# A change to a kernel

A Trainium2 kernel in Tile. Each change is traced through the code before it is run; then its result is given, and at the end why.

## The inputs

From the reference program:

~~~python
D_MODEL = 1024
BATCH = 1
SEQ = 256
DEPTH = 2
D_MIX = D_MODEL
D_ATTN = D_MIX // 2
D_POOL = D_MIX - D_ATTN
N_HEADS = 8
HEAD_DIM = D_ATTN // N_HEADS
ROT_DIM = HEAD_DIM // 4
ROPE_THETA = 500000.0
MOBA_BLOCK = 256
MOBA_TOPK = 3
Q_CHUNK = 32
POOL_WINDOWS = (2, 4, 8, 16)
N_POOL_GROUPS = len(POOL_WINDOWS)
POOL_GROUP = D_POOL // N_POOL_GROUPS
D_IN = 3 * D_ATTN + D_POOL
N_EXPERTS = 16
N_EXPERT_GROUPS = 4
EXPERTS_PER_GROUP = N_EXPERTS // N_EXPERT_GROUPS
TOP_K = 2
D_EXPERT = 512
DEEPNORM_ALPHA = (2 * DEPTH) ** 0.25
DEEPNORM_BETA = (8 * DEPTH) ** -0.25
N_MOD = 6
LN_EPS = 1e-5
NEG_INF = -1e30
kernel_name = "hymba_moba_pool_grouped_moe_deepnorm"
_drawn_inputs = setup_inputs
def setup_inputs(seed: int = 0) -> dict:
    key = jax.random.key(seed)
    ks = jax.random.split(key, 20)
    f32 = jnp.float32
    nrm = lambda k, shape, s: jax.random.normal(k, shape, f32) * s
    x = jax.random.normal(ks[0], (BATCH, SEQ, D_MODEL), f32)
    c = jax.random.normal(ks[1], (BATCH, D_MODEL), f32)
    w_mod = nrm(ks[2], (DEPTH, D_MODEL, N_MOD * D_MODEL), 0.5 * D_MODEL ** -0.5)
    b_mod = nrm(ks[3], (DEPTH, N_MOD * D_MODEL), 0.02)
    w_in = nrm(ks[4], (DEPTH, D_MODEL, D_IN), D_MODEL ** -0.5)
    col_scale = jnp.concatenate([jnp.ones((2 * D_ATTN,), f32),
                                 jnp.full((D_ATTN,), DEEPNORM_BETA, f32),
                                 jnp.ones((D_POOL,), f32)])
    w_in = w_in * col_scale
    w_pool = nrm(ks[5], (DEPTH, N_POOL_GROUPS, POOL_GROUP, POOL_GROUP), POOL_GROUP ** -0.5 * DEEPNORM_BETA)
    pool_scale = 1.0 + nrm(ks[6], (DEPTH, D_POOL), 0.1)
    w_out = nrm(ks[7], (DEPTH, D_MIX, D_MODEL), D_MIX ** -0.5 * DEEPNORM_BETA)
    ln1_g = 1.0 + nrm(ks[8], (DEPTH, D_MODEL), 0.05)
    ln1_b = nrm(ks[9], (DEPTH, D_MODEL), 0.02)
    w_router = nrm(ks[10], (D_MODEL, N_EXPERTS), D_MODEL ** -0.5)
    router_bias = nrm(ks[11], (N_EXPERTS,), 0.01)
    w_gate = nrm(ks[12], (DEPTH, N_EXPERTS, D_MODEL, D_EXPERT), D_MODEL ** -0.5)
    w_up = nrm(ks[13], (DEPTH, N_EXPERTS, D_MODEL, D_EXPERT), D_MODEL ** -0.5)
    w_down = nrm(ks[14], (DEPTH, N_EXPERTS, D_EXPERT, D_MODEL), D_EXPERT ** -0.5 * DEEPNORM_BETA)
    ln2_g = 1.0 + nrm(ks[15], (DEPTH, D_MODEL), 0.05)
    ln2_b = nrm(ks[16], (DEPTH, D_MODEL), 0.02)
    return {"x": x, "c": c, "w_mod": w_mod, "b_mod": b_mod, "w_in": w_in,
            "w_pool": w_pool, "pool_scale": pool_scale, "w_out": w_out,
            "ln1_g": ln1_g, "ln1_b": ln1_b, "w_router": w_router,
            "router_bias": router_bias, "w_gate": w_gate, "w_up": w_up,
            "w_down": w_down, "ln2_g": ln2_g, "ln2_b": ln2_b}
def setup_inputs(seed=0):
    import zlib
    import numpy as np
    out = dict(_drawn_inputs(seed))
    spreads = {}
    factors = {'b_mod': 3.182, 'pool_scale': 6.646}
    for name, (base, spread) in spreads.items():
        noise = np.random.default_rng([zlib.crc32(name.encode()), seed]).standard_normal(out[name].shape)
        drawn = base * np.exp(spread * noise) if base else spread * noise
        out[name] = __import__('jax').numpy.asarray(drawn.astype(out[name].dtype))
    for name, factor in factors.items():
        out[name] = (out[name] * factor).astype(out[name].dtype)
    return out
~~~

## The kernel

This version passes the check below.

~~~python
import math
from contextlib import ExitStack
import concourse.bass as bass
import concourse.tile as tile
from concourse import mybir
from concourse._compat import with_exitstack
F = mybir.dt.float32
BF = mybir.dt.bfloat16
FR = mybir.dt.float32r
I32 = mybir.dt.int32
AF = mybir.ActivationFunctionType
OP = mybir.AluOpType
AX = mybir.AxisListType
D = 1024
S = 256
DEPTH = 2
NH = 8
DH = 64
NE = 16
DE = 512
CAP = 64
NPAIR = NE // 2
WINDOWS = (2, 4, 8, 16)
ALPHA = (2 * DEPTH) ** 0.25
EPS = 1e-5
NEG = -1e30
NS = 20
SCRATCH = 2048
OFF = 1000.0
class Stream:
    def __init__(self, nc, pool, limit):
        self.nc, self.pool, self.limit = nc, pool, limit
        self.items, self.tiles = [], {}
        self.issued = 0
        self.live = 0
    def add(self, key, src):
        self.items.append((key, src))
    def pump(self):
        while self.issued < len(self.items) and self.live < self.limit:
            key, src = self.items[self.issued]
            self.issued += 1
            if callable(src):
                src()
                continue
            t = self.pool.tile([128, 2048], F, name="wr")
            v = t[:, 0:src.shape[1] * src.shape[2]].rearrange("p (a b) -> p a b", a=src.shape[1])
            self.nc.sync.dma_start(v, src)
            self.tiles[key] = v
            self.live += 1
    def allow(self, limit):
        self.limit = limit
        self.pump()
    def get(self, key):
        return self.tiles[key]
    def free(self, key):
        del self.tiles[key]
        self.live -= 1
        self.pump()
@with_exitstack
def tile_trunk(ctx, tc, x, c, w_mod, b_mod, w_in, w_pool, pool_scale, w_out, ln1_g, ln1_b,
               w_router, router_bias, w_gate, w_up, w_down, ln2_g, ln2_b, rope_t, out):
    nc = tc.nc
    V, A, P, T = nc.vector, nc.scalar, nc.gpsimd, nc.tensor
    const = ctx.enter_context(tc.tile_pool(name="const", bufs=1))
    ring = ctx.enter_context(tc.tile_pool(name="ring", bufs=NS))
    big = ctx.enter_context(tc.tile_pool(name="big", bufs=1))
    s2p = ctx.enter_context(tc.tile_pool(name="s2p", bufs=7))
    prt = ctx.enter_context(tc.tile_pool(name="prt", bufs=1))
    s1p = ctx.enter_context(tc.tile_pool(name="s1p", bufs=3))
    tiny = ctx.enter_context(tc.tile_pool(name="tiny", bufs=2))
    psp = ctx.enter_context(tc.tile_pool(name="psp", bufs=8, space=bass.MemoryType.PSUM))
    ctx.enter_context(tc.manual_schedule())
    def ps():
        return psp.tile([128, 512], F, name="ps")
    def slot(dt=F):
        return ring.tile([128, 2048], dt, name="wr")
    def s2(n=512):
        return s2p.tile([128, 512], F, name="s2")[:, :n]
    st = Stream(nc, ring, 4)
    def add_mod(l, v):
        for q in range(4):
            st.add(("m", l, v, q), w_mod[l].rearrange("(p k) n -> p k n", k=8)
                   [:, 2 * q:2 * q + 2, v * D:(v + 1) * D])
    def add_in(l):
        w = w_in[l].rearrange("(k p) n -> p k n", p=128)
        for q in range(4):
            st.add(("in", l, "qk", q), w[:, 2 * q:2 * q + 2, 0:D])
        for i, nm in ((3, "p"), (2, "v")):
            for q in range(2):
                st.add(("in", l, nm, q), w[:, 4 * q:4 * q + 4, i * 512:(i + 1) * 512])
    def add_out(l):
        for q in (2, 3, 0, 1):
            st.add(("out", l, q), w_out[l].rearrange("(k p) n -> p k n", p=128)[:, 2 * q:2 * q + 2, :])
    def pieces(nm, i):
        last = i == NPAIR - 1
        if nm == "d":
            return [(0, 4, 0), (0, 2, 1), (2, 4, 1)] if last else [(0, 4, 0), (0, 4, 1)]
        return [(0, 4, 0), (4, 6, 0), (6, 8, 0)] if last and nm == "u" else [(0, 4, 0), (4, 8, 0)]
    def add_pair(l, i):
        for nm, w in (("g", w_gate), ("u", w_up), ("d", w_down)):
            for q, (k0, k1, n) in enumerate(pieces(nm, i)):
                for e in (2 * i, 2 * i + 1):
                    st.add((nm, l, e, q), w[l, e].rearrange("(p k) n -> p k n", p=128)[:, k0:k1, n * 512:(n + 1) * 512])
    xt = big.tile([128, 2, D], F, name="xt")
    wps = {}
    def load_wp(l):
        wps[l] = const.tile([128, 4, 128], F, name="wp", bufs=1)
        nc.sync.dma_start(wps[l], w_pool[l].rearrange("g c e -> c g e"))
    add_mod(0, 1)
    st.add("x", lambda: nc.sync.dma_start(xt, x[0].rearrange("(t p) d -> p t d", p=128)))
    add_mod(0, 0)
    for l in range(DEPTH):
        add_in(l)
        st.add(("wp", l), lambda l=l: load_wp(l))
        for v in (2, 4, 3):
            add_mod(l, v)
        add_out(l)
        add_mod(l, 5)
        if l + 1 < DEPTH:
            add_mod(l + 1, 1)
        for i in range(NPAIR):
            add_pair(l, i)
        if l + 1 < DEPTH:
            add_mod(l + 1, 0)
    cc = const.tile([128, 8], F, name="cc")
    nc.sync.dma_start(cc, c.rearrange("a (p k) -> (a p) k", k=8))
    st.pump()
    condT = const.tile([128, 8, 32], F, name="condT")
    P.memset(condT, 0.0)
    th = tiny.tile([128, 8], F, name="th")
    A.activation(th, cc, AF.Tanh, scale=0.5)
    V.tensor_scalar(th, th, 0.5, 0.5, op0=OP.mult, op1=OP.add)
    V.tensor_mul(condT[:, :, 0], th, cc)
    NV = DEPTH * 6
    first = slot()
    brow, zt = first[:, 0:D], first[:, D:D + 512]
    A.dma_start(brow[0:NV], b_mod.rearrange("l (v d) -> (l v) d", d=D))
    norms = (ln1_g, ln1_b, ln2_g, ln2_b)
    P.memset(zt[0:32], 0.0)
    for j, a in enumerate(norms):
        A.dma_start(zt[4 * j:4 * j + 4], a.rearrange("l (n d) -> (l n) d", n=2))
    for j, v in enumerate((2, 5)):
        A.dma_start(zt[16 + 4 * j:20 + 4 * j], b_mod[:, v * D:(v + 1) * D].rearrange("l (n d) -> l n d", n=2))
    psrow = const.tile([8, 128], F, name="psrow")
    A.dma_start(psrow, pool_scale.rearrange("l (g p) -> (l g) p", p=128))
    cs = const.tile([128, 2, 16], F, name="cs")
    A.dma_start(cs, rope_t)
    wr = const.tile([128, 8, 32], F, name="wr_")
    P.memset(wr, 0.0)
    A.dma_start(wr[:, :, 0:NE], w_router.rearrange("(p k) e -> p k e", k=8))
    rb = const.tile([128, NE], F, name="rb")
    A.dma_start(rb, bass.AP(tensor=router_bias.tensor, offset=router_bias.offset, ap=[[0, 128], [1, NE]]))
    st.allow(NS - 1)
    jp = const.tile([128, 128], I32, name="jp")
    P.iota(jp, pattern=[[1, 128]], base=0, channel_multiplier=-1)
    ident = const.tile([128, 128], F, name="ident")
    V.tensor_scalar(ident, jp, 0.0, None, op0=OP.is_equal)
    mhalf = const.tile([128, 1], F, name="mhalf")
    V.memset(mhalf, -0.5)
    mask = const.tile([128, 128], F, name="mask")
    V.tensor_scalar(mask, jp, 0.0, NEG, op0=OP.is_gt, op1=OP.mult)
    tri = const.tile([128, 128], BF, name="tri")
    V.tensor_scalar(tri, jp, 0.0, None, op0=OP.is_gt)
    ones = const.tile([128, 128], BF, name="ones")
    V.memset(ones, 1.0)
    onesf = const.tile([128, 1], F, name="onesf")
    V.memset(onesf, 1.0)
    slots = const.tile([128, 128], F, name="slots")
    P.iota(slots, pattern=[[1, 128]], base=-int(OFF), channel_multiplier=0, allow_small_or_imprecise_dtypes=True)
    selm = const.tile([128, 2], F, name="selm")
    V.tensor_add(selm, ident[:, 0:64:32], ident[:, 64:128:32])
    sel16 = const.tile([128, 32], F, name="sel16")
    V.reduce_sum(sel16, ident.rearrange("p (j e) -> p e j", e=32), axis=AX.X)
    before = const.tile([128, 4, 4], F, name="before")
    V.memset(before, 0.0)
    for i in range(1, 4):
        V.memset(before[:, i, 0:i], 1.0)
    firstw = const.tile([128, 4], F, name="firstw")
    for g in range(4):
        V.memset(firstw[:, g:g + 1], 4.0 - g)
    rcnt = const.tile([128, 4, 16], F, name="rcnt")
    P.iota(rcnt, pattern=[[0, 4], [1, 16]], base=1, channel_multiplier=0, allow_small_or_imprecise_dtypes=True)
    for g, w in enumerate(WINDOWS):
        V.tensor_scalar(rcnt[:, g], rcnt[:, g], float(w), None, op0=OP.min)
    V.reciprocal(rcnt, rcnt)
    pscol = const.tile([128, 8], F, name="pscol")
    bcol = const.tile([128, 2, 8, 16], F, name="bcol")
    rowz = const.tile([128, 512], BF, name="rowz")
    selz = const.tile([128, 32], BF, name="selz")
    def bias_cols():
        t_ = ps()
        T.transpose(t_[:, 0:8], psrow, ident[0:8, 0:8])
        A.copy(pscol, t_[:, 0:8])
        b = ps()
        bv = b[:, 0:256].rearrange("p (m k r) -> p m k r", m=2, k=8)
        for k in range(8):
            T.transpose(bv[:, 0, k, 0:NV], brow[0:NV, k * 128:(k + 1) * 128], ident[0:NV, 0:NV])
            T.transpose(bv[:, 1, k, 0:NV], brow[0:NV, k::8], ident[0:NV, 0:NV])
        A.copy(bcol[:, :, :, 0:NV], bv[:, :, :, 0:NV])
    def row_parts():
        z = ps()
        id3 = s2(96)
        V.tensor_copy(id3[0:32].rearrange("p (g r) -> p g r", g=3), ident[0:32, None, 0:32].to_broadcast([32, 3, 32]))
        T.matmul(z[0:96], id3[0:32], zt[0:32], start=True, stop=True)
        zr, zb = s2(), s2p.tile([128, 512], BF, name="s2")
        P.memset(rowz, 0.0)
        V.tensor_copy(zb[0:96], z[0:96])
        V.tensor_copy(rowz[0:32], zb[0:32])
        V.tensor_sub(zr[0:96], z[0:96], zb[0:96])
        V.tensor_copy(zb[0:96], zr[0:96])
        V.tensor_copy(rowz[32:64], zb[32:64])
        V.tensor_sub(zr[0:96], zr[0:96], zb[0:96])
        V.tensor_copy(rowz[64:96], zr[64:96])
        V.tensor_add(selz, ident[:, 0:32], ident[:, 32:64])
        V.tensor_add(selz, selz, ident[:, 64:96])
    colt = {}
    gb = {}
    macc = {}
    def mod_mm(l, v):
        acc = ps()
        for q in range(4):
            w = st.get(("m", l, v, q))
            for kk in range(2):
                for n in range(2):
                    j = 2 * kk + n
                    T.matmul(acc[32 * j:32 * j + 32, :], condT[:, 2 * q + kk, :], w[:, kk, n * 512:(n + 1) * 512],
                             start=(q == 0), stop=(q == 3))
            st.free(("m", l, v, q))
        macc[l, v] = acc
    def mod_fin(l, v):
        acc = macc.pop((l, v))
        part = prt.tile([128, 512], F, name="part")
        A.copy(part, acc)
        if v == 5:
            return lambda: spread(l, v, [(selm[:, n:n + 1], part) for n in range(2)])
        b = ps()
        for k in range(4):
            T.transpose(b[:, k * 128:(k + 1) * 128], part[:, k * 128:(k + 1) * 128], ident)
        col = const.tile([128, 8], F, name=f"col{v}", bufs=2)
        V.reduce_sum(col.rearrange("p (n k) -> p n k", n=2),
                     b.rearrange("p (k o n r) -> p n k o r", k=4, o=2, n=2)[:, :, :, :, 0], axis=AX.X)
        V.scalar_tensor_tensor(col, col, 1.0 if v == 1 else 0.0, bcol[:, 0, :, 6 * l + v], op0=OP.add, op1=OP.add)
        colt[l, v] = col
    def spread(l, v, parts):
        t = big.tile([128, D], F, name="gb")
        for n, (sel, src) in enumerate(parts):
            b = ps()
            r = 16 + 4 * (2, 5).index(v) + 2 * l + n
            T.matmul(b, sel.to_broadcast([128, 128]), src, start=True, stop=False)
            T.matmul(b, selz[:, r:r + 1].to_broadcast([128, 128]), rowz, start=False, stop=True)
            A.copy(t[:, n * 512:(n + 1) * 512], b)
        gb[l, v] = t
    def mod_dve(l, v, acc):
        for q in range(4):
            w = st.get(("m", l, v, q))
            for kk in range(2):
                k = 2 * q + kk
                if k == 0:
                    V.tensor_scalar(acc, w[:, kk], condT[:, k, 0:1], None, op0=OP.mult)
                else:
                    V.scalar_tensor_tensor(acc, w[:, kk], condT[:, k, 0:1], acc, op0=OP.mult, op1=OP.add)
            st.free(("m", l, v, q))
    def mod_dve_fin(l, v, acc):
        if v == 2:
            spread(l, v, [(onesf, acc[:, n * 512:(n + 1) * 512]) for n in range(2)])
            return
        col = const.tile([128, 8], F, name=f"col{v}", bufs=2)
        for h in range(2):
            b = ps()
            for k in range(4):
                T.transpose(b[:, k * 128:(k + 1) * 128], acc[:, 4 * h + k::8], ident)
            V.reduce_sum(col[:, 4 * h:4 * h + 4], b.rearrange("p (k r) -> p k r", k=4), axis=AX.X)
        V.scalar_tensor_tensor(col, col, 1.0 if v == 4 else 0.0, bcol[:, 1, :, 6 * l + v], op0=OP.add, op1=OP.add)
        colt[l, v] = col
    def stats(src):
        b = tiny.tile([128, 2, 6], F, name="bn")
        for h in range(2):
            V.bn_stats(b[:, h, :], src[:, h * 512:(h + 1) * 512])
        return stats_end(b)
    def stats_end(b):
        mv = tiny.tile([128, 2], F, name="mv")
        V.bn_aggr(mv, b)
        rs = tiny.tile([128, 1], F, name="rs")
        V.tensor_scalar_add(rs, mv[:, 1:2], EPS)
        P.tensor_tensor(rs, rs, mhalf, op=OP.pow)
        return mv, rs
    def plain(dst, src):
        mv, rs = stats(src)
        V.tensor_scalar(dst, src, mv[:, 0:1], rs, op0=OP.subtract, op1=OP.mult)
    def affine(dst, src, tmp, G, B, st_=None):
        mv, rs = st_ or stats(src)
        V.scalar_tensor_tensor(tmp, src, mv[:, 0:1], G, op0=OP.subtract, op1=OP.mult)
        V.scalar_tensor_tensor(dst, tmp, rs, B, op0=OP.mult, op1=OP.add)
    def norm_rows(l, j):
        w = slot()
        ts = [w[:, 0:D], w[:, D:2 * D]]
        for i, t in enumerate(ts):
            for n in range(2):
                r = 4 * (j + i) + 2 * l + n
                b = ps()
                T.matmul(b, selz[:, r:r + 1].to_broadcast([128, 128]), rowz, start=True, stop=True)
                A.copy(t[:, n * 512:(n + 1) * 512], b)
        return ts
    def enter(l, t, hT, xn):
        for h in range(2):
            b = ps()
            for k in range(4):
                kk = 4 * h + k
                T.transpose(b[:, k * 128:(k + 1) * 128], xn[:, t, kk * 128:(kk + 1) * 128], ident)
            for k in range(4):
                kk = 4 * h + k
                o, i = hT[:, kk, t * 128:(t + 1) * 128], b[:, k * 128:(k + 1) * 128]
                if h and t:
                    V.tensor_scalar(o, i, colt[l, 1][:, kk:kk + 1], colt[l, 0][:, kk:kk + 1], op0=OP.mult, op1=OP.add)
                else:
                    A.activation(o, i, AF.Identity, scale=colt[l, 1][:, kk:kk + 1], bias=colt[l, 0][:, kk:kk + 1])
    def mixer(l, hT, xn, ready):
        pq = [[ps(), ps()] for _ in range(2)]
        def qk_mm(t):
            for q in range(4):
                w = st.get(("in", l, "qk", q))
                for kk in range(2):
                    for n in range(2):
                        k = 2 * q + kk
                        T.matmul(pq[t][n], hT[:, k, t * 128:(t + 1) * 128], w[:, kk, n * 512:(n + 1) * 512],
                                 start=(k == 0), stop=(k == 7))
                if t:
                    st.free(("in", l, "qk", q))
        ready(0)
        qk_mm(0)
        ready(1)
        st.allow(NS - 6)
        qk = big.tile([128, 2, D], F, name="xn")
        for t in range(2):
            if t:
                qk_mm(1)
            A.activation(qk[:, t, 0:512], pq[t][0], AF.Copy, scale=DH ** -0.5)
            A.copy(qk[:, t, 512:1024], pq[t][1])
        acc2 = slot()
        acc = {2: acc2[:, 0:D], 4: acc2[:, D:2 * D]}
        mod_dve(l, 2, acc[2])
        if l:
            mod_dve(l, 4, acc[4])
        rope(qk)
        if not l:
            mod_dve(l, 4, acc[4])
        def fin_shift():
            mod_dve_fin(l, 2, acc[2])
            mod_dve_fin(l, 4, acc[4])
            acc[3] = slot()[:, 0:D]
        pp = [ps(), ps()]
        for q in range(2):
            w = st.get(("in", l, "p", q))
            for kk in range(4):
                k = 4 * q + kk
                for g in range(4):
                    T.matmul(pp[g // 2][:, (g % 2) * 256:(g % 2) * 256 + 256], w[:, kk, g * 128:(g + 1) * 128], hT[:, k, :],
                             start=(k == 0 and g % 2 == 0), stop=(k == 7), skip_group_check=True)
            st.free(("in", l, "p", q))
        zw = slot()
        pz = zw[:, 0:1088].rearrange("p (g s) -> p g s", g=4)
        SB = zw[:, 1088:1904].rearrange("p (g s) -> p g s", g=3)
        SA = slot()[:, 0:1088].rearrange("p (g s) -> p g s", g=4)
        P.memset(pz[:, :, 0:16], 0.0)
        for t in range(2):
            A.copy(pz[:, 2 * t:2 * t + 2, 16:272], pp[t].rearrange("p (g s) -> p g s", g=2))
        pr = pool(pz, SA, SB)
        if l:
            fin_shift()
        w = slot()
        qT = w[:, 0:D].rearrange("p (c s) -> p c s", c=4)
        kT = w[:, D:2 * D].rearrange("p (c s) -> p c s", c=4)
        T0 = w[:, 0:D].rearrange("p (h s) -> p h s", h=8)
        for t in range(2):
            for n, dst in ((0, qT), (1, kT)):
                b = ps()
                for cq in range(4):
                    T.transpose(b[:, cq * 128:(cq + 1) * 128], qk[:, t, n * 512 + cq * 128:n * 512 + (cq + 1) * 128], ident)
                (A.copy if n else V.tensor_copy)(dst[:, :, t * 128:(t + 1) * 128], b.rearrange("p (c s) -> p c s", c=4))
        b0 = [ps(), ps()]
        for cq in range(4):
            for o in range(2):
                T.matmul(b0[o][:, cq * 128:(cq + 1) * 128], qT[64 * o:64 * o + 64, cq, 0:128],
                         kT[64 * o:64 * o + 64, cq, 0:128], start=True, stop=True)
        b1 = [[ps(), ps()] for _ in range(2)]
        for cq in range(4):
            for o in range(2):
                T.matmul(b1[cq // 2][o][:, (cq % 2) * 256:(cq % 2) * 256 + 256], qT[64 * o:64 * o + 64, cq, 128:256],
                         kT[64 * o:64 * o + 64, cq, :], start=True, stop=True)
        w = slot()
        vt = w[:, 0:D].rearrange("p (t d) -> p t d", t=2)
        P0 = w[:, D:2 * D].rearrange("p (c o s) -> p c o s", c=4, o=2)
        w = slot()
        P1 = [w[:, hf * D:(hf + 1) * D].rearrange("p (c o s) -> p c o s", c=2, o=2) for hf in range(2)]
        nm = tiny.tile([128, 3, 8], F, name="nm", bufs=1)
        sm = tiny.tile([128, 3, 8], F, name="sm", bufs=1)
        def softmax(i, Pt, bk, n, nh):
            for o in range(2):
                v = bk[o].rearrange("p (c s) -> p c s", c=nh)
                V.tensor_add(v[:, :, n - 128:n], v[:, :, n - 128:n], mask[:, None, :].to_broadcast([128, nh, 128]))
                V.tensor_reduce(nm[:, i, o:2 * nh:2], v, axis=AX.X, op=OP.max, negate=True)
                for c_ in range(nh):
                    j = 2 * c_ + o
                    A.activation(Pt[:, c_, o], v[:, c_], AF.Exp, bias=nm[:, i, j:j + 1], accum_out=sm[:, i, j:j + 1])
        def normal(i, Pt, n, nh):
            V.reciprocal(sm[:, i, 0:2 * nh], sm[:, i, 0:2 * nh])
            V.tensor_mul(Pt, Pt, sm[:, i, 0:2 * nh].rearrange("p (c o) -> p c o", o=2)[:, :, :, None]
                         .to_broadcast([128, nh, 2, n]))
        softmax(0, P0, b0, 128, 4)
        softmax(1, P1[0], b1[0], 256, 2)
        normal(0, P0, 128, 4)
        softmax(2, P1[1], b1[1], 256, 2)
        pv = [ps(), ps()]
        P0h = P0.rearrange("p c o s -> p (c o) s")
        for q in range(2):
            w = st.get(("in", l, "v", q))
            for kk in range(4):
                k = 4 * q + kk
                for t in range(2):
                    T.matmul(pv[t], hT[:, k, t * 128:(t + 1) * 128], w[:, kk, :], start=(k == 0), stop=(k == 7))
            st.free(("in", l, "v", q))
            if q == 0:
                for j in range(2):
                    b = ps()
                    for hh in range(4):
                        T.transpose(b[:, hh * 128:(hh + 1) * 128], P0h[:, 4 * j + hh], ident)
                    A.copy(T0[:, 4 * j:4 * j + 4], b.rearrange("p (h s) -> p h s", h=4))
        for t in range(2):
            A.copy(vt[:, t], pv[t])
        normal(1, P1[0], 256, 2)
        normal(2, P1[1], 256, 2)
        catT = big.tile([128, 8, S], F, name="hT")
        pool_out(l, pr, catT)
        if not l:
            fin_shift()
        mod_dve(l, 3, acc[3])
        b = ps()
        for cq in range(4):
            for o in range(2):
                h = 2 * cq + o
                T.matmul(b[64 * o:64 * o + 64, cq * 128:(cq + 1) * 128], vt[:, 0, h * 64:(h + 1) * 64], T0[:, h],
                         start=True, stop=True, skip_group_check=True)
        A.copy(catT[:, 0:4, 0:128], b.rearrange("p (c s) -> p c s", c=4))
        G, B = norm_rows(l, 0)
        w = slot()
        xn2 = [w[:, t * D:(t + 1) * D] for t in range(2)]
        xnT = slot().rearrange("p (k s) -> p k s", k=8)
        st.allow(NS - 6)
        py = [[ps(), ps()] for _ in range(2)]
        def out_mm(t):
            for n in range(2):
                for q in (2, 3, 0, 1):
                    w = st.get(("out", l, q))
                    for kk in range(2):
                        k = 2 * q + kk
                        T.matmul(py[t][n], catT[:, k, t * 128:(t + 1) * 128], w[:, kk, n * 512:(n + 1) * 512],
                                 start=(q == 2 and kk == 0), stop=(q == 1 and kk == 1))
                    if t == 1 and n == 1:
                        st.free(("out", l, q))
        sc2, g1 = colt[l, 4], gb[l, 2]
        wrp = const.tile([128, 8, 32], F, name="wrp", bufs=1)
        P.tensor_mul(wrp, wr, sc2[:, :, None].to_broadcast([128, 8, 32]))
        def norms_of(t):
            z = xn2[t]
            bn = tiny.tile([128, 2, 6], F, name="bn")
            for n in range(2):
                c0 = slice(n * 512, (n + 1) * 512)
                V.tensor_mul(z[:, c0], py[t][n], g1[:, c0])
                V.scalar_tensor_tensor(z[:, c0], xt[:, t, c0], ALPHA, z[:, c0], op0=OP.mult, op1=OP.add)
                V.bn_stats(bn[:, n, :], z[:, c0])
            affine(xt[:, t], z, z, G, B, stats_end(bn))
            plain(z, xt[:, t])
        def turn(t):
            for h in range(2):
                b = ps()
                for k in range(4):
                    T.transpose(b[:, k * 128:(k + 1) * 128], xn2[t][:, 4 * h + k::8], ident)
                A.copy(xnT[:, 4 * h:4 * h + 4, t * 128:(t + 1) * 128], b.rearrange("p (k s) -> p k s", k=4))
        out_mm(0)
        norms_of(0)
        for hf in range(2):
            T1 = [s2().rearrange("p (h s) -> p h s", h=4) for _ in range(2)]
            Ph = P1[hf].rearrange("p c o s -> p (c o) s")
            for j in range(2):
                b = ps()
                for hh in range(4):
                    T.transpose(b[:, hh * 128:(hh + 1) * 128], Ph[:, hh, j * 128:(j + 1) * 128], ident)
                A.copy(T1[j], b.rearrange("p (h s) -> p h s", h=4))
            b = ps()
            for c2 in range(2):
                for j in range(2):
                    for o in range(2):
                        hh = 2 * c2 + o
                        h = 4 * hf + hh
                        T.matmul(b[64 * o:64 * o + 64, c2 * 128:(c2 + 1) * 128], vt[:, j, h * 64:(h + 1) * 64], T1[j][:, hh],
                                 start=(j == 0), stop=(j == 1), skip_group_check=True)
            A.copy(catT[:, 2 * hf:2 * hf + 2, 128:256], b[:, 0:256].rearrange("p (c s) -> p c s", c=2))
        mod_dve_fin(l, 3, acc[3])
        st.allow(NS - 3)
        sh2 = colt[l, 3]
        out_mm(1)
        bb = ps()
        for k in range(8):
            j = k % 4
            T.matmul(bb[32 * j:32 * j + 32, 0:1], wr[:, k, :], sh2[:, k:k + 1], start=(k < 4), stop=(k >= 4))
        rbias = const.tile([128, 1], F, name="rbias", bufs=1)
        A.copy(rbias, bb[:, 0:1])
        rpart = s2(S)
        def logits(t):
            bl = ps()
            for k in range(8):
                j = k % 4
                T.matmul(bl[32 * j:32 * j + 32, 0:128], wrp[:, k, :], xnT[:, k, t * 128:(t + 1) * 128],
                         start=(k < 4), stop=(k >= 4))
            A.activation(rpart[:, t * 128:(t + 1) * 128], bl[:, 0:128], AF.Identity, bias=rbias)
        xh = big.tile([128, 2, D], FR, name="hT")
        xl = big.tile([128, 2, D], FR, name="xn")
        def split(t):
            P.tensor_sub(xl[:, t], xn2[t], xh[:, t].bitcast(F))
        turn(0)
        A.copy(xh[:, 0], xn2[0])
        logits(0)
        mod_mm(l, 5)
        gate = mod_fin(l, 5)
        if l + 1 < DEPTH:
            mod_mm(l + 1, 1)
        norms_of(1)
        split(0)
        turn(1)
        logits(1)
        pl = ps()
        lg = [pl[:, t * 16:t * 16 + 16] for t in range(2)]
        for t in range(2):
            T.matmul(lg[t], rpart[:, t * 128:(t + 1) * 128], sel16[:, 0:NE], start=True, stop=True)
        return xh, xl, xn2, lg, split, gate
    def rope(qk):
        for t in range(2):
            r = qk[:, t].rearrange("p (h d) -> p h d", d=DH)
            x1, x2 = r[:, :, 0:8], r[:, :, 8:16]
            co = cs[:, t:t + 1, 0:8].to_broadcast([128, 16, 8])
            si = cs[:, t:t + 1, 8:16].to_broadcast([128, 16, 8])
            tm = s2().rearrange("p (a h d) -> p a h d", a=4, d=8)
            V.tensor_mul(tm[:, 0], x1, co)
            V.tensor_mul(tm[:, 1], x2, si)
            V.tensor_mul(tm[:, 2], x2, co)
            V.tensor_mul(tm[:, 3], x1, si)
            V.tensor_sub(x1, tm[:, 0], tm[:, 1])
            V.tensor_add(x2, tm[:, 2], tm[:, 3])
    def pool(pz, SA, SB):
        P.tensor_add(SA[:, :, 1:272], pz[:, :, 1:272], pz[:, :, 0:271])
        P.tensor_add(SB[:, :, 3:272], SA[:, 1:4, 3:272], SA[:, 1:4, 1:270])
        P.tensor_add(SA[:, 2:4, 7:272], SB[:, 1:3, 7:272], SB[:, 1:3, 3:268])
        P.tensor_add(SB[:, 2, 16:272], SA[:, 3, 16:272], SA[:, 3, 8:264])
        res = []
        for g, w in enumerate(WINDOWS):
            s_ = SB[:, g - 1] if g % 2 else SA[:, g]
            P.tensor_mul(s_[:, 16:32], s_[:, 16:32], rcnt[:, g])
            P.tensor_scalar(s_[:, 32:272], s_[:, 32:272], 1.0 / w, 0.0, op0=OP.mult, op1=OP.add)
            P.tensor_sub(s_[:, 16:272], s_[:, 16:272], pz[:, g, 16:272])
            res.append(s_[:, 16:272])
        return res
    def pool_out(l, res, catT):
        wp = wps[l]
        for g2 in range(2):
            b = ps()
            for i in range(2):
                g = 2 * g2 + i
                T.matmul(b[:, i * 256:(i + 1) * 256], wp[:, g, :], res[g], start=True, stop=True)
            for i in range(2):
                g = 2 * g2 + i
                A.activation(catT[:, 4 + g, :], b[:, i * 256:(i + 1) * 256], AF.Identity,
                             scale=pscol[:, 4 * l + g:4 * l + g + 1])
    def router(l, lg, xh, xn2, split, gate):
        def tn(shape, name, dt=F):
            return tiny.tile([128] + shape, dt, name=name, bufs=1)
        mx = tn([2], "r_mx")
        sm = tn([2], "r_sm")
        ex = tn([2, 16], "r_ex")
        for t in range(2):
            V.tensor_reduce(mx[:, t:t + 1], lg[t], axis=AX.X, op=OP.max, negate=True)
            A.activation(ex[:, t], lg[t], AF.Exp, bias=mx[:, t:t + 1], accum_out=sm[:, t:t + 1])
        A.copy(xh[:, 1], xn2[1])
        split(1)
        gate()
        V.reciprocal(sm, sm)
        se = tn([8, 4], "r_se")
        sv = se.rearrange("p (t g) e -> p t (g e)", t=2)
        V.tensor_mul(sv, ex, sm[:, :, None].to_broadcast([128, 2, 16]))
        V.tensor_add(sv, sv, rb[:, None, :].to_broadcast([128, 2, 16]))
        gt = tn([8, 4, 4], "r_gt")
        eq = tn([8, 4, 4], "r_eq")
        si = se[:, :, :, None].to_broadcast([128, 8, 4, 4])
        sj = se[:, :, None, :].to_broadcast([128, 8, 4, 4])
        V.tensor_tensor(gt, sj, si, op=OP.is_gt)
        V.tensor_tensor(eq, sj, si, op=OP.is_equal)
        V.tensor_mul(eq, eq, before[:, None, :, :].to_broadcast([128, 8, 4, 4]))
        V.tensor_add(gt, gt, eq)
        rk = tn([8, 4], "r_rk")
        V.reduce_sum(rk, gt, axis=AX.X)
        tp = tn([8, 4], "r_tp")
        V.scalar_tensor_tensor(tp, rk, 1.5, se, op0=OP.is_lt, op1=OP.mult)
        gs = tn([2, 4], "r_gs")
        V.reduce_sum(gs.rearrange("p t g -> p (t g)"), tp, axis=AX.X)
        gm = tn([2], "r_gm")
        V.reduce_max(gm, gs, axis=AX.X)
        fg = tn([2, 4], "r_fg")
        V.tensor_tensor(fg, gs, gm[:, :, None].to_broadcast([128, 2, 4]), op=OP.is_equal)
        V.tensor_mul(fg, fg, firstw[:, None, :].to_broadcast([128, 2, 4]))
        V.reduce_max(gm, fg, axis=AX.X)
        V.tensor_tensor(fg, fg, gm[:, :, None].to_broadcast([128, 2, 4]), op=OP.is_equal)
        M = tn([2, 16], "r_M", BF)
        V.scalar_tensor_tensor(M.rearrange("p t (g e) -> p (t g) e", g=4), rk, 1.5,
                               fg.rearrange("p t g -> p (t g)")[:, :, None].to_broadcast([128, 8, 4]),
                               op0=OP.is_lt, op1=OP.mult)
        pb = ps()
        pos = pb[:, 0:32].rearrange("p (t e) -> p t e", t=2)
        T.matmul(pos[:, 0], tri, M[:, 0], start=True, stop=True)
        T.matmul(pos[:, 1], ones, M[:, 0], start=True, stop=False)
        T.matmul(pos[:, 1], tri, M[:, 1], start=False, stop=True)
        pc = ps()
        T.matmul(pc[:, 0:16], ones, M[:, 0], start=True, stop=False)
        T.matmul(pc[:, 0:16], ones, M[:, 1], start=False, stop=True)
        posm = tn([2, 16], "r_posm")
        V.scalar_tensor_tensor(posm, M, -OFF, pos, op0=OP.mult, op1=OP.add)
        def rest():
            gates = tn([2, 16], "r_gates")
            V.tensor_mul(gates, ex, M)
            V.reduce_sum(mx, gates, axis=AX.X)
            V.reciprocal(mx, mx)
            V.tensor_scalar(mx, mx, 0.5, None, op0=OP.mult)
            V.tensor_mul(gates, gates, mx[:, :, None].to_broadcast([128, 2, 16]))
            cnt = tiny.tile([128, 17], I32, name="r_cnt", bufs=1)
            V.tensor_copy(cnt[:, 0:16], pc[:, 0:16])
            V.reduce_max(cnt[:, 16:17], pc[:, 0:16], axis=AX.X)
            return gates, cnt
        return posm, rest
    def experts(l, xh, xl, posm, rest):
        sc2, sh2 = colt[l, 4], colt[l, 3]
        XE, GC, STt, GU, ACT, AT, O = {}, {}, {}, {}, {}, {}, {}
        SX, SG = {}, {}
        def onehot(i):
            e0 = 2 * i
            Sx = s2p.tile([128, 2, 4, 64], FR, name="s2")
            for t in range(2):
                V.tensor_tensor(Sx[:, t], slots[:, None, 0:64].to_broadcast([128, 4, 64]),
                                posm[:, t, e0:e0 + 4, None].to_broadcast([128, 4, 64]), op=OP.is_equal)
            SX[i] = Sx
        def gated(i):
            Sg = s2().rearrange("p (t e s) -> p t e s", t=2, e=4)
            V.tensor_mul(Sg, SX[i].bitcast(F), gates[:, :, 2 * i:2 * i + 4, None].to_broadcast([128, 2, 4, 64]))
            SG[i] = Sg
        def gather(i):
            Sx = SX[i]
            xe = slot().rearrange("p (k s) -> p k s", k=8)
            for h in range(4):
                b = ps()
                for k in range(2):
                    n = 0
                    for t in range(2):
                        for xs in (xh, xl):
                            T.matmul(b[:, k * 256:(k + 1) * 256], xs[:, t, 2 * h + k::8],
                                     Sx[:, t].rearrange("p e s -> p (e s)"), start=(n == 0), stop=(n == 3))
                            n += 1
                for k in range(2):
                    kk = 2 * h + k
                    o = xe[:, kk]
                    if h % 2:
                        V.tensor_scalar(o, b[:, k * 256:(k + 1) * 256], sc2[:, kk:kk + 1], sh2[:, kk:kk + 1],
                                        op0=OP.mult, op1=OP.add)
                    else:
                        A.activation(o, b[:, k * 256:(k + 1) * 256], AF.Identity, scale=sc2[:, kk:kk + 1],
                                     bias=sh2[:, kk:kk + 1])
            XE[i] = XE[i + 1] = xe
        def scatter(i):
            for j in range(2):
                b = ps()
                for t in range(2):
                    T.transpose(b[:, t * 128:(t + 1) * 128], SG[i][:, t, 2 * j:2 * j + 2].rearrange("p e s -> p (e s)"), ident)
                so = s1p.tile([128, S], FR, name="sT", bufs=3)
                V.tensor_scalar(so, b[:, 0:S], 0.0, None, op0=OP.is_gt)
                gc = tiny.tile([128, 1], F, name="gc", bufs=3)
                V.reduce_sum(gc, b[:, 0:S], axis=AX.X)
                STt[i + j], GC[i + j] = so, gc
        def gate_up(i):
            bs = {}
            for nm in ("g", "u"):
                bs[nm] = ps()
                for q, (k0, k1, _) in enumerate(pieces(nm, i)):
                    for k in range(k0, k1):
                        for j in range(2):
                            c0 = 128 * (i % 2) + 64 * j
                            T.matmul(bs[nm][64 * j:64 * j + 64, :], XE[i][:, k, c0:c0 + 64],
                                     st.get((nm, l, 2 * i + j, q))[:, k - k0, :], start=(k == 0), stop=(k == 7))
                    for j in range(2):
                        st.free((nm, l, 2 * i + j, q))
            GU[i] = bs
        def silu(i):
            bs = GU.pop(i)
            th = s2()
            A.activation(th, bs["g"], AF.Tanh, scale=0.5)
            V.scalar_tensor_tensor(th, th, 1.0, bs["g"], op0=OP.add, op1=OP.mult)
            a = s2()
            V.tensor_mul(a, th, bs["u"])
            ACT[i] = a
        def act_t(i):
            b = ps()
            for k in range(4):
                T.transpose(b[:, k * 128:(k + 1) * 128], ACT[i][:, k::4], ident)
            a = s2().rearrange("p (k s) -> p k s", k=4)
            A.copy(a, b.rearrange("p (k s) -> p k s", k=4))
            AT[i] = a
        def down(i):
            last = i == NPAIR - 1
            w = slot(FR)
            O[i] = oh, ol = w[:, 0:D], w[:, D:2 * D]
            bo = [ps(), ps()]
            for q, (k0, k1, n) in enumerate(pieces("d", i)):
                for k in range(k0, k1):
                    for j in range(2):
                        T.matmul(bo[n][64 * j:64 * j + 64, :], AT[i][:, k, 64 * j:64 * j + 64],
                                 st.get(("d", l, 2 * i + j, q))[:, k - k0, :], start=(k == 0), stop=(k == 3))
                for j in range(2):
                    st.free(("d", l, 2 * i + j, q))
                if k1 < 4:
                    continue
                o = s2()
                c0 = slice(n * 512, (n + 1) * 512)
                V.scalar_tensor_tensor(o, bo[n], GC[i], g2[:, c0], op0=OP.mult, op1=OP.mult)
                if last and n:
                    break
                A.copy(oh[:, c0], o)
                V.tensor_sub(ol[:, c0], o, oh[:, c0].bitcast(F))
            if last:
                for t in range(2):
                    combine_mm(i, t, 0, XB[t][0], False)
                    V.bn_stats(bn[t][:, 0, :], XB[t][0])
                for t in range(2):
                    T.matmul(XB[t][1], STt[i][:, t * 128:(t + 1) * 128].bitcast(F), o, start=False, stop=True)
                    V.bn_stats(bn[t][:, 1, :], XB[t][1])
        def combine_mm(i, t, n, b, start=True):
            for j, o in enumerate(O[i]):
                T.matmul(b, STt[i][:, t * 128:(t + 1) * 128], o[:, n * 512:(n + 1) * 512], start=(start and j == 0), stop=(j == 1))
        def combine(i, ts=(0, 1)):
            for t in ts:
                for n in range(2):
                    c0 = slice(n * 512, (n + 1) * 512)
                    b = ps()
                    combine_mm(i, t, n, b)
                    V.tensor_add(xt[:, t, c0], xt[:, t, c0], b)
        bn = [tiny.tile([128, 2, 6], F, name="bnx") for _ in range(2)]
        def over(e, base, n, w0, w1, xo):
            pe = tiny.tile([128, 2], F, name="o_pe", bufs=1)
            V.tensor_scalar(pe, posm[:, :, e], -float(base), None, op0=OP.add)
            Sx = s2p.tile([128, 2, 128], FR, name="s2")
            V.tensor_tensor(Sx[:, :, 0:n], slots[:, None, 0:n].to_broadcast([128, 2, n]),
                            pe[:, :, None].to_broadcast([128, 2, n]), op=OP.is_equal)
            Sg = s2(256).rearrange("p (t s) -> p t s", t=2)
            V.tensor_mul(Sg[:, :, 0:n], Sx[:, :, 0:n].bitcast(F), gates[:, :, e, None].to_broadcast([128, 2, n]))
            xe = xo.rearrange("p (k s) -> p k s", k=8)
            for h in range(2):
                b = ps()
                for k in range(4):
                    m = 0
                    for t in range(2):
                        for xs in (xh, xl):
                            T.matmul(b[:, k * 128:k * 128 + n], xs[:, t, 4 * h + k::8], Sx[:, t, 0:n],
                                     start=(m == 0), stop=(m == 3))
                            m += 1
                for k in range(4):
                    kk = 4 * h + k
                    V.tensor_scalar(xe[:, kk, 0:n], b[:, k * 128:k * 128 + n], sc2[:, kk:kk + 1], sh2[:, kk:kk + 1],
                                    op0=OP.mult, op1=OP.add)
            b = ps()
            for t in range(2):
                T.transpose(b[0:n, t * 128:(t + 1) * 128], Sg[:, t, 0:n], ident)
            sg = s2(S)
            V.tensor_copy(sg[0:n], b[0:n, 0:S])
            bs = []
            for w in (w_gate, w_up):
                acc = ps()
                for q in range(4):
                    t_ = (w0, w1)[q % 2].rearrange("p (k n) -> p k n", k=2)
                    P.dma_start(t_, w[l, e].rearrange("(p k) n -> p k n", p=128)[:, 2 * q:2 * q + 2, :])
                    for kk in range(2):
                        k = 2 * q + kk
                        T.matmul(acc[0:n, :], xe[:, k, 0:n], t_[:, kk, :], start=(k == 0), stop=(k == 7))
                bs.append(acc)
            th = s2()
            A.activation(th[0:n], bs[0][0:n], AF.Tanh, scale=0.5)
            V.scalar_tensor_tensor(th[0:n], th[0:n], 1.0, bs[0][0:n], op0=OP.add, op1=OP.mult)
            a = s2()
            V.tensor_mul(a[0:n], th[0:n], bs[1][0:n])
            b = ps()
            for k in range(4):
                T.transpose(b[:, k * 128:k * 128 + n], a[0:n, k::4], ident[0:n, 0:n])
            aT = s2().rearrange("p (k s) -> p k s", k=4)
            V.tensor_copy(aT[:, :, 0:n], b.rearrange("p (k s) -> p k s", k=4)[:, :, 0:n])
            bo = [ps(), ps()]
            for k in range(4):
                t_ = (w0, w1)[k % 2]
                P.dma_start(t_, w_down[l, e].rearrange("(p k) n -> p k n", p=128)[:, k, :])
                for m in range(2):
                    T.matmul(bo[m][0:n, :], aT[:, k, 0:n], t_[:, m * 512:(m + 1) * 512], start=(k == 0), stop=(k == 3))
            o = xo
            for m in range(2):
                V.tensor_mul(o[0:n, m * 512:(m + 1) * 512], bo[m][0:n], g2[0:n, m * 512:(m + 1) * 512])
            for t in range(2):
                for m in range(2):
                    b = ps()
                    T.matmul(b, sg[0:n, t * 128:(t + 1) * 128], o[0:n, m * 512:(m + 1) * 512], start=True, stop=True)
                    V.tensor_add(xt[:, t, m * 512:(m + 1) * 512], xt[:, t, m * 512:(m + 1) * 512], b)
        def past():
            w_ = slot()
            ws = w_[:, 0:D], w_[:, D:2 * D], slot()[:, 0:D]
            most = nc.values_load(cnt[0:1, 16:17], min_val=0, max_val=S)
            with tc.If(most > CAP):
                for e in range(NE):
                    ce = nc.values_load(cnt[0:1, e:e + 1], min_val=0, max_val=S)
                    with tc.If(ce > CAP):
                        over(e, CAP, 128, *ws)
                        with tc.If(ce > CAP + 128):
                            over(e, CAP + 128, S - CAP - 128, *ws)
        g2 = gb[l, 5]
        st.allow(NS - 1)
        onehot(0)
        gather(0)
        gates, cnt = rest()
        for t in range(2):
            A.activation(xt[:, t], xt[:, t], AF.Copy, scale=ALPHA)
        for i in range(NPAIR):
            if i == NPAIR - 2:
                st.allow(NS - 5)
            if i == NPAIR - 1:
                combine(i - 1)
                past()
                nrm = norm_rows(l, 2)
                XB = [[ps() for _ in range(2)] for _ in range(2)]
                for t in range(2):
                    for n in range(2):
                        T.matmul(XB[t][n], ident, xt[:, t, n * 512:(n + 1) * 512], start=True, stop=False)
            more = i % 2 and i + 1 < NPAIR
            if more:
                onehot(i + 1)
                gated(i + 1)
            gate_up(i)
            if i == 0:
                st.allow(NS - 2)
                gated(0)
                scatter(0)
                if l + 1 < DEPTH:
                    mod_fin(l + 1, 1)
            silu(i)
            if 0 < i < NPAIR - 1:
                combine(i - 1, (0, 1) if more else (0,))
            act_t(i)
            if more:
                gather(i + 1)
                scatter(i + 1)
            elif 0 < i < NPAIR - 1:
                combine(i - 1, (1,))
            down(i)
        def norm(t, n, dst, mv, rs):
            c0 = slice(n * 512, (n + 1) * 512)
            V.scalar_tensor_tensor(dst, XB[t][n], mv[:, 0:1], nrm[0][:, c0], op0=OP.subtract, op1=OP.mult)
            V.scalar_tensor_tensor(dst, dst, rs, nrm[1][:, c0], op0=OP.mult, op1=OP.add)
        return [stats_end(b) for b in bn], norm
    mod_mm(0, 1)
    bias_cols()
    mod_fin(0, 1)
    for l in range(DEPTH):
        hT = big.tile([128, 8, S], F, name="hT")
        xn = big.tile([128, 2, D], F, name="xn")
        if l == 0:
            mod_mm(0, 0)
            for t in range(2):
                mv, rs = stats(xt[:, t])
                V.tensor_scalar(xn[:, t], xt[:, t], mv[:, 0:1], rs, op0=OP.subtract, op1=OP.mult)
            mod_fin(0, 0)
            def ready(t):
                enter(0, t, hT, xn)
                if t:
                    row_parts()
        else:
            mod_mm(l, 0)
            def ready(t):
                b = tiny.tile([128, 2, 6], F, name="bn")
                for n in range(2):
                    c0 = slice(n * 512, (n + 1) * 512)
                    norm(t, n, xt[:, t, c0], *ends[t])
                    V.bn_stats(b[:, n, :], xt[:, t, c0])
                mv, rs = stats_end(b)
                V.tensor_scalar(xn[:, t], xt[:, t], mv[:, 0:1], rs, op0=OP.subtract, op1=OP.mult)
                if not t:
                    mod_fin(l, 0)
                enter(l, t, hT, xn)
        xh, xl, xn2, lg, split, gate = mixer(l, hT, xn, ready)
        r = router(l, lg, xh, xn2, split, gate)
        ends, norm = experts(l, xh, xl, *r)
    for t in range(2):
        for n in range(2):
            c0 = slice(n * 512, (n + 1) * 512)
            norm(t, n, xt[:, t, c0], *ends[t])
            if t:
                nc.sync.dma_start(out[0, 128:256, c0], xt[:, t, c0])
        if not t:
            nc.sync.dma_start(out[0, 0:128, :], xt[:, t])
_INS = ["x", "c", "w_mod", "b_mod", "w_in", "w_pool", "pool_scale", "w_out", "ln1_g", "ln1_b", "w_router",
        "router_bias", "w_gate", "w_up", "w_down", "ln2_g", "ln2_b"]
def _rope_table():
    import numpy as np
    inv = np.float32(500000.0) ** (-(np.arange(8, dtype=np.float32) * np.float32(2.0) / np.float32(16)))
    ang = np.arange(S, dtype=np.float32)[:, None] * inv[None, :].astype(np.float32)
    t = np.concatenate([np.cos(ang), np.sin(ang)], axis=1).astype(np.float32)
    return np.ascontiguousarray(t.reshape(2, 128, 16).transpose(1, 0, 2))
def kernel(**inputs):
    import numpy as _np
    import concourse.bacc as _bacc
    import concourse.tile as _tile
    from concourse import mybir as _mybir
    from concourse.bass_utils import run_bass_kernel_spmd as _run
    nc = _bacc.Bacc("TRN2", target_bir_lowering=False, num_devices=1, dynamic_dma_scratch_size=SCRATCH)
    arrays, args = {}, []
    inputs = dict(inputs)
    inputs["rope"] = _rope_table()
    for name in _INS + ["rope"]:
        a = _np.ascontiguousarray(inputs[name])
        arrays[f"in_{name}_dram"] = a
        args.append(nc.dram_tensor(f"in_{name}_dram", a.shape, _mybir.dt.from_np(a.dtype), kind="ExternalInput").ap())
    args.append(nc.dram_tensor("out_0_dram", (1, S, D), _mybir.dt.float32, kind="ExternalOutput").ap())
    with _tile.TileContext(nc) as tc:
        tile_trunk(tc, *args)
    r = _run(nc, [arrays], core_ids=[0])
    return r.results[0]["out_0_dram"]
~~~

## The check

Each version is built for the chip and then run in the instruction-level simulator with its race detector on. The run must end, and the outputs must be finite and agree with the reference within bounds. A version can fail by a data race, a semaphore race, a deadlock, NaN or inf, wrong values, a read of memory that it has not written, or a refusal by the build. The simulator fills memory that was never written with NaN and refuses most reads of bytes that still belong to an earlier tile. Tile gives a tile its slot at its first write; tiles of one tag take their slots in the order in which the code first writes them, while other ready work may be reordered; a deadlock over slots is found when the kernel is built.

## Change 1, to the kernel above

~~~diff
--- before.py
+++ after.py
@@ -693,6 +693,10 @@
                                      st.get((nm, l, 2 * i + j, q))[:, k - k0, :], start=(k == 0), stop=(k == 7))
                     for j in range(2):
                         st.free((nm, l, 2 * i + j, q))
+                if i == NPAIR - 1 and nm == "g":
+                    for t in range(2):
+                        for n in range(2):
+                            combine_mm(i - 1, t, n, XB[t][n], False, False)
             GU[i] = bs
         def silu(i):
             bs = GU.pop(i)
@@ -737,9 +741,10 @@
                 for t in range(2):
                     T.matmul(XB[t][1], STt[i][:, t * 128:(t + 1) * 128].bitcast(F), o, start=False, stop=True)
                     V.bn_stats(bn[t][:, 1, :], XB[t][1])
-        def combine_mm(i, t, n, b, start=True):
+        def combine_mm(i, t, n, b, start=True, stop=True):
             for j, o in enumerate(O[i]):
-                T.matmul(b, STt[i][:, t * 128:(t + 1) * 128], o[:, n * 512:(n + 1) * 512], start=(start and j == 0), stop=(j == 1))
+                T.matmul(b, STt[i][:, t * 128:(t + 1) * 128], o[:, n * 512:(n + 1) * 512],
+                         start=(start and j == 0), stop=(stop and j == 1))
         def combine(i, ts=(0, 1)):
             for t in ts:
                 for n in range(2):
@@ -828,16 +833,8 @@
         for t in range(2):
             A.activation(xt[:, t], xt[:, t], AF.Copy, scale=ALPHA)
         for i in range(NPAIR):
-            if i == NPAIR - 2:
+            if i == NPAIR - 3:
                 st.allow(NS - 5)
-            if i == NPAIR - 1:
-                combine(i - 1)
-                past()
-                nrm = norm_rows(l, 2)
-                XB = [[ps() for _ in range(2)] for _ in range(2)]
-                for t in range(2):
-                    for n in range(2):
-                        T.matmul(XB[t][n], ident, xt[:, t, n * 512:(n + 1) * 512], start=True, stop=False)
             more = i % 2 and i + 1 < NPAIR
             if more:
                 onehot(i + 1)
@@ -858,6 +855,13 @@
                 scatter(i + 1)
             elif 0 < i < NPAIR - 1:
                 combine(i - 1, (1,))
+            if i == NPAIR - 2:
+                past()
+                nrm = norm_rows(l, 2)
+                XB = [[ps() for _ in range(2)] for _ in range(2)]
+                for t in range(2):
+                    for n in range(2):
+                        T.matmul(XB[t][n], ident, xt[:, t, n * 512:(n + 1) * 512], start=True, stop=False)
             down(i)
         def norm(t, n, dst, mv, rs):
             c0 = slice(n * 512, (n + 1) * 512)
~~~

### Trace

1. The hunks.
- Hunk 1, `gate_up`: at i = 7, after the "g" matmuls, eight matmuls add pair 6 into `XB[t][n]` (PSUM tag "ps") with start and stop off. They read `STt[6]` and `O[6]`.
- Hunk 2, `combine_mm`: new `stop` parameter, default True.
- Hunk 3: `st.allow(NS - 5)` moves from i = 6 to i = 5. `combine(6)` into `xt` is removed.
- Hunk 4: `past()`, `norm_rows(l, 2)`, the four `XB` tiles and their identity matmuls move to i = 6, just before `down(6)`. This touches tags "ps" (8 slots) and "wr" (20 slots).

2. Values. At i = 6, `more` is 0, so `combine(5, (0,))` and `combine(5, (1,))` both precede the moved block. `xt` then holds ALPHA·x plus pairs 0 to 5, and `past()` adds the overflow. The identity matmuls copy that into `XB`. Hunk 1 adds pair 6 and `down(7)` adds pair 7. At i = 7 both `0 < i < NPAIR - 1` tests fail, so every pair is added once.

3. Writers. `STt[6]` and `STt[7]` come from `scatter(6)` at i = 5. Tag "sT" has 3 slots and no later scatter in the layer claims one. `O[6]` is written whole by `down(6)`, since `last` is false. `XB` is bound at i = 6, before `gate_up(7)` uses the name. Operands are the float32r pairs that `down(7)` already feeds into `XB[t][0]`: SBUF inputs, 512 fp32 columns out.

4. Accumulation. Each `XB` tile is [128, 512] fp32, one bank. The identity matmul has `start=True` and sets the bits on all four quadrants. The Trainium skill, page "PSUM — Partial Sum Buffer", states that a later matmul without the first flag adds where bits are set, and that the last flag changes nothing. The "g" and "u" groups use other banks, so they clear none of these bits.

5. PSUM slots: do four long-lived banks starve the rest? `XB` is held until `norm`, in the next layer or, for the last layer, in the closing loop.
- `down(6)`: 4 + `bo[0]`, `bo[1]` = 6. Each is released by the VectorE read into `o`.
- `gate_up(7)`: 4 + "g", "u" = 6, or 8 while `bo` drains. That drain needs `s2` slots and the "wr" slot of `O[6]`.
- `act_t(7)`: one more, 7 at most once `bo` is gone.
- `down(7)`: `bo` again, after `silu(7)` has read "g" and "u".
- `past()` runs before `XB` is first written, so `over` has all 8 banks.
The peak fits in 8.

6. Ring slots, the main suspicion. A pair has 12 stream pieces (g 4, u 4, d 4). Pair 7 has 16 (4, 6, 6). `free` pumps a new load only while `live < limit`.
- Entering i = 5 the limit was 18, so live is 18. With limit 15, the first three frees of `gate_up(5)` issue nothing, and live settles at 15.
- Other "wr" tiles at `gate_up(5)`: `XE[4]` and `O[4]`, total at most 20.
- `gather(6)`: `XE[4]` was last read by `gate_up(5)` and `O[4]` by `combine(4)`. 15 + `xe` = 16. `down(5)` makes 17.
- i = 6, moved block: `O[5]` is finished after `combine(5, (1,))`. Held are 15 + `XE[6]` + two `past` tiles + `nrm` = 19.
- `down(6)`: the two `past` tiles have no reader after the `If`, so they release. 15 + `XE[6]` + `nrm` + `O[6]` = 18. Even counting them, the total is 20.
- `gate_up(7)`: 18. `XE[6]` ends after the "u" matmuls and `O[6]` after hunk 1.
- `down(7)`: 15 + `nrm` + `O[7]` = 17.
No first write waits on a reader traced after it.

7. Is every `st.get` key issued? After `down(6)` the 15 live pieces are the first 15 of pair 7's 16. `gate_up(7)` needs two at a time, and its first frees issue the last "d" piece. In layer 0 the four `("m", 1, 0, q)` pieces follow before `mod_mm(1, 0)`. No lookup fails.

8. Tag "s2", 7 slots, inside `over` at the new place. `AT[6]` is now live across `past()`, because `down(6)` reads it afterwards. `ACT[6]`, `th`, `SX[6]` and `SG[6]` have had their last reads. `over` takes `Sx`, `Sg`, `sg`, `th`, `a`, `aT`: six. With `AT[6]` that is 7, exactly the pool. The nested `over` needs six more, after the outer six have been read for the last time in the enclosing branch, so 7 again suffices. `gc` has 3 slots with `GC[6]` and `GC[7]` live, and `over` takes none.

9. Removed waits. `combine(6)` ordered VectorE writes of `xt` behind `O[6]`. `xt` no longer depends on pair 6. The identity matmuls read `xt` after `combine(5)` and `past()` as traced read-after-write dependencies. The next write of `xt` is in `norm`, which reads the finished `XB`. Hunk 1's neighbours on TensorE are the "g" and "u" matmuls into other banks. The page "TensorE: Matmul & The Clock Gate" states that matmuls start and end in program order. The first non-TensorE access to `XB` is `bn_stats` in `down(7)`, after its final matmuls.

10. Weighing. No certain fault was found. The tightest counts are "wr" at 19 to 20 of 20 and "s2" at 7 of 7, so a slot deadlock at build is the leading residual risk. The riskiest new access is hunk 1's accumulation into `XB[t][n]` without a start flag. It is closed by `T.matmul(XB[t][n], ident, xt[...], start=True, stop=False)` at i = 6. The version is expected to pass.

Verdict before the run: it passes the check (chance of passing: 77 in 100).

### Result

The version deadlocked.

~~~text
DeadlockException: Deadlock detected!
Tile s2_2071 (needed by I-2053, BassTileConditionalBlock from kernel.py::821) is waiting for a slot of tag 's2' (without tag= or offset=, a tile's tag is its name) of pool 's2p' (bufs=7); only 1 of that tag's slots is held (by s2_2027), but this control-flow block can't start until as many are free as its body uses.
If the tiles on a line above must be live at the same time, raise bufs= for their tag or give some of them another tag.
  line 934, in kernel: with _tile.TileContext(nc) as tc:
~~~

## Trying a fix

The message says that block I-2053 cannot start: `s2_2027` holds one of the 7 `s2` slots, and the block waits until as many are free as its body uses. Six are free, so the body must count seven. One `over` call writes `Sx`, `Sg`, `sg`, `th`, `a` and `aT`; `past()` traces many such calls under one outer `If`, so its demand is not one call's six. The holder is likely `AT[6]`: `act_t(6)` writes it and `down(6)` reads it only after the block, a cycle. Placing `past()` between those two set this off; step 8 counted six beside the held tile. A repair that only moves `past()` must run it with no `s2` tile live. After `silu(6)`, `ACT[6]` or `AT[6]` is always live; before `gate_up(6)`, none is. Overflow only adds to `xt`, so it may precede `combine(5)`.

~~~diff
--- before.py
+++ after.py
@@ -836,4 +836,6 @@
             if i == NPAIR - 3:
                 st.allow(NS - 5)
+            if i == NPAIR - 2:
+                past()
             more = i % 2 and i + 1 < NPAIR
             if more:
@@ -857,5 +859,4 @@
                 combine(i - 1, (1,))
             if i == NPAIR - 2:
-                past()
                 nrm = norm_rows(l, 2)
                 XB = [[ps() for _ in range(2)] for _ in range(2)]
~~~

At the top of i = 6, `AT[5]`, `SX[6]`, `SG[6]` and the outputs of `down(5)` have had their last reads, so all seven `s2` slots can clear. All eight PSUM banks can too. The ring holds 15 stream tiles, `XE[6]`, `O[5]` and two overflow tiles: 19 of 20. `combine(5)` still finishes before the identity matmuls. The remaining risk is another resource counted for the whole block, or a later ring wait, and it looks small. Chance of passing: 87 in 100.

The patched version passed the check.

The run confirms that this placement builds and passes the check; the patched version was not run on a chip. It cures the fault and keeps the early `XB` and pair 6's accumulation in PSUM. It gives up having `gate_up(6)` and `combine(5)` ahead of the overflow block. "After `silu(6)`, `ACT[6]` or `AT[6]` is always live" is false: both are dead after `down(6)`, another place for `past()`, with the identity matmuls after it.

## Why change 1 failed

The rule comes from the message: a `tc.If` block cannot start until as many slots of a tag are free as its body uses. The body of `tc.If(most > CAP)` holds 16 × 2 calls of `over`, 192 tiles, so it can use the whole pool. The original kernel met the rule by running `past()` after `down(6)` and `combine(6)`, when no tile of the tag awaited a reader.

At the moved place `AT[6]` is the only `s2` tile written before the block, by `act_t(6)`, and read after it, by `down(6)`, so the block waits for a slot that is freed only by code after it.

On a chip. The build stops while the instructions are being ordered, so no program exists and nothing reaches a chip.

The trace in hindsight. Step 8 reached the right tag and the right tile, then closed wrongly: "six. With `AT[6]` that is 7, exactly the pool", and for the nested call "so 7 again suffices". It counted slots as in straight-line code, one `over` at a time, and assumed without checking that a conditional block takes slots while it runs.

The printed code showed far more tiles under one outer `tc.If` than `bufs=7`, and a passing kernel that entered `past()` with none live. The move gave up that condition, and a count with no slot to spare should have been left open.

Step 10 listed "s2" at 7 of 7 only as a residual risk, and its "The version is expected to pass" was false. The counts in steps 5 to 7 recount correctly. Step 6's 19 "wr" tiles at the moved block were not tested, since the patched version moves that block. No run showed a second fault.

To carry over. When a change moves a `tc.If` block, list for every tag that its body allocates the tiles written before the block and read after it. Where `tc.manual_schedule()` fixes the order, as here, those tiles and the slots that the body uses must fit in the tag together; where the body can use every slot, as here, one such tile can stop the build.
